# A change to a kernel

A Trainium2 kernel in Tile. Each change is traced through the code before it is run; then its result is given, and at the end why.

## The inputs

From the reference program:

~~~python
D_MODEL = 1024
BATCH = 1
SEQ = 2048
DEPTH = 1
DEC_BATCH = 1
DEC_SEQ = 32
PAST_LEN = 256
CHUNK = 64
BAND_CHUNKS = 8
A_WINDOW = BAND_CHUNKS * CHUNK
N_HEADS_A = 8
HEAD_DIM_A = 64
WIDTH_A = N_HEADS_A * HEAD_DIM_A
REL_CLIP = 256
N_HEADS_B = 4
KEY_DIM_B = 64
VAL_DIM_B = 128
WIDTH_BK = N_HEADS_B * KEY_DIM_B
WIDTH_BV = N_HEADS_B * VAL_DIM_B
GATE_RANK = 16
GATE_TAU = 16.0
GLA_BLOCK = 16
N_MEM = 256
N_HEADS_MEM = 4
HEAD_DIM_MEM = D_MODEL // N_HEADS_MEM
D_FF = -(-(8 * D_MODEL) // (3 * 256)) * 256
MIX_WIDTH = WIDTH_A + WIDTH_BV
IN_SIZES = (WIDTH_A, WIDTH_A, WIDTH_A, WIDTH_BK, WIDTH_BK, WIDTH_BV, GATE_RANK, WIDTH_BV)
IN_OFFSETS = tuple(int(v) for v in np.cumsum(IN_SIZES)[:-1])
IN_WIDTH = sum(IN_SIZES)
EPS = 1e-6
kernel_name = "hybrid_chunkband_gla_stream_step"
_drawn_inputs = setup_inputs
def setup_inputs(seed: int = 0) -> dict:
    key = jax.random.key(seed)
    ks = iter(jax.random.split(key, 40))
    nrm = lambda shape, scale: jax.random.normal(next(ks), shape, jnp.float32) * scale
    gain = lambda shape: 1.0 + nrm(shape, 0.05)
    a_keep = min(A_WINDOW, PAST_LEN)
    L = DEPTH
    return {
        "x_prompt": nrm((BATCH, SEQ, D_MODEL), 1.0),
        "x_sample": nrm((DEC_BATCH, DEC_SEQ, D_MODEL), 1.0),
        "mem_prompt": nrm((BATCH, N_MEM, D_MODEL), 1.0),
        "cache_a_k": nrm((L, DEC_BATCH, a_keep, N_HEADS_A, HEAD_DIM_A), 1.0),
        "cache_a_v": nrm((L, DEC_BATCH, a_keep, N_HEADS_A, HEAD_DIM_A), 1.0),
        "state_gla": nrm((L, DEC_BATCH, N_HEADS_B, KEY_DIM_B, VAL_DIM_B), 1.0),
        "cache_mem_k": nrm((L, DEC_BATCH, N_MEM, N_HEADS_MEM, HEAD_DIM_MEM), 1.0),
        "cache_mem_v": nrm((L, DEC_BATCH, N_MEM, N_HEADS_MEM, HEAD_DIM_MEM), 1.0),
        "g_pre_mix": gain((L, D_MODEL)),
        "w_in": nrm((L, D_MODEL, IN_WIDTH), D_MODEL ** -0.5),
        "rel_bias": nrm((L, N_HEADS_A, 2 * REL_CLIP + 1), 0.2),
        "w_alpha2": nrm((L, GATE_RANK, WIDTH_BK), GATE_RANK ** -0.5),
        "b_alpha": nrm((L, WIDTH_BK), 0.1),
        "g_gla_out": gain((L, WIDTH_BV)),
        "w_o": nrm((L, MIX_WIDTH, D_MODEL), MIX_WIDTH ** -0.5),
        "g_post_mix": gain((L, D_MODEL)),
        "g_pre_mem": gain((L, D_MODEL)),
        "g_mem": gain((L, D_MODEL)),
        "w_mq": nrm((L, D_MODEL, D_MODEL), D_MODEL ** -0.5),
        "w_mk": nrm((L, D_MODEL, D_MODEL), D_MODEL ** -0.5),
        "w_mv": nrm((L, D_MODEL, D_MODEL), D_MODEL ** -0.5),
        "w_mo": nrm((L, D_MODEL, D_MODEL), D_MODEL ** -0.5),
        "g_post_mem": gain((L, D_MODEL)),
        "g_pre_ffn": gain((L, D_MODEL)),
        "w_ffn_gate": nrm((L, D_MODEL, D_FF), D_MODEL ** -0.5),
        "w_ffn_up": nrm((L, D_MODEL, D_FF), D_MODEL ** -0.5),
        "w_ffn_down": nrm((L, D_FF, D_MODEL), D_FF ** -0.5),
        "g_post_ffn": gain((L, D_MODEL)),
    }
def setup_inputs(seed=0):
    import zlib
    import numpy as np
    out = dict(_drawn_inputs(seed))
    spreads = {}
    factors = {}
    for name, (base, spread) in spreads.items():
        noise = np.random.default_rng([zlib.crc32(name.encode()), seed]).standard_normal(out[name].shape)
        drawn = base * np.exp(spread * noise) if base else spread * noise
        out[name] = __import__('jax').numpy.asarray(drawn.astype(out[name].dtype))
    for name, factor in factors.items():
        out[name] = (out[name] * factor).astype(out[name].dtype)
    return out
~~~

## The kernel

This version passes the check below. Parts that the changes do not touch are left out, as marked.

~~~python
from contextlib import ExitStack
from functools import partial
import concourse.bass as bass
import concourse.tile as tile
from concourse import mybir
from concourse._compat import with_exitstack
F32 = mybir.dt.float32
F32R = mybir.dt.float32r
AF = mybir.ActivationFunctionType
ALU = mybir.AluOpType
AX = mybir.AxisListType
PSUM = bass.MemoryType.PSUM
DRAM = bass.MemoryType.DRAM
P = 128
D = 1024
KT = D // P
TP = 2048
TS = 32
T = TP + TS
HA = 8
HB = 4
NMEM = 256
DFF = 2816
NF = DFF // P
EPS = 1e-6
BIG = 1.0e30
def even_split(total, cap):
    n = -(-total // cap)
    base = (total // n) // 2 * 2
    out = [base] * n
    left = total - base * n
    i = 0
    while left > 0:
        out[i] += 2
        left -= 2
        i += 1
    return out
@with_exitstack
def encoder_step(ctx, tc, ins, outs):
    nc = tc.nc
    PE, ACT, DVE, POOL, SP = nc.tensor, nc.scalar, nc.vector, nc.gpsimd, nc.sync
    ACT.preload_act_table_set("natural_log_exp_and_others")
    cpool = ctx.enter_context(tc.tile_pool(name="cpool", bufs=1))
# ... lines 44 to 63 stand in the diff
            flip[0] += 1
            lo_eng = lo_set[0][flip[0] % len(lo_set[0])]
        lo_eng.tensor_tensor(out=lo, in0=src, in1=hi.bitcast(F32), op=ALU.subtract)
    def rstd_of(pool, ps_ap, n, count, name, bufs=2):
        r = pool.tile([P, n], F32, tag="rstd", name=name, bufs=bufs)
        ACT.activation(r, ps_ap, AF.Ln, bias=eps_t, scale=1.0 / count)
        ACT.activation(r, r, AF.Exp, scale=-0.5)
        return r
    def norm_fm(pool, pspool, xs, n, name, tag="dense"):
        acc = pool.tile([P, n], F32, tag="nacc", name=name + "_acc")
        for k in range(KT):
            if k == 0:
                ACT.activation(acc, xs[k], AF.Square)
            else:
                sq = pool.tile([P, n], F32, tag="nsq", name=f"{name}_sq{k}")
                ACT.activation(sq, xs[k], AF.Square)
                (POOL if k % 2 else DVE).tensor_tensor(out=acc, in0=acc, in1=sq, op=ALU.add)
        ps = pspool.tile([P, 512], F32, tag=tag, name=name + "_ps")
        PE.matmul(ps[:, :n], lhsT=ones, rhs=acc, start=True, stop=True)
        return rstd_of(pool, ps[:, :n], n, D, name + "_r")
    def apply_split(pool, xs, g, r, n, dst, name):
        for k in range(KT):
            hf = pool.tile([P, n], F32, tag="hf", name=f"{name}_hf{k}")
            DVE.scalar_tensor_tensor(out=hf, in0=xs[k], scalar=g[:, k : k + 1], in1=r, op0=ALU.mult, op1=ALU.mult)
            hi, lo = dst[k]
            split(hi, lo, hf, POOL)
    def w_piece(wp, src, name, lo_eng=None):
        kk, m = src.shape[1], src.shape[2]
        with tc.high_priority(offset=PRI):
            raw = wp.tile([P, 512], F32, tag="wraw", name=name + "_r")[:, : kk * m].rearrange("p (k m) -> p k m", k=kk)
            SP.dma_start(raw, src)
# ... lines 95 to 99 left out
    def load_w(wp, src, c0, width, name, lo_eng=None):
        kk = 512 // max(width, 128)
        res = []
        for k0 in range(0, KT, kk):
            v = src[k0 * P : (k0 + kk) * P, c0 : c0 + width].rearrange("(k p) m -> p k m", p=P)
# ... lines 105 to 107 left out
    def mm3(ps, parts, first=True, last=True):
# ... lines 109 to 111 left out
        for i, (a, b) in enumerate(seq):
            PE.matmul(ps, lhsT=a, rhs=b, start=first and i == 0, stop=last and i == len(seq) - 1)
    BLK = [(0, 512), (512, 512), (1024, 512), (1536, 544)]
    NB = len(BLK)
    x0d = [dpool.tile([D, n], F32, name=f"x0d{b}") for b, (_, n) in enumerate(BLK)]
    hd = [dpool.tile([D, n], F32, name=f"hd{b}") for b, (_, n) in enumerate(BLK)]
    qad = [[dpool.tile([P, n], F32, name=f"qad{b}_{c}") for c in range(4)] for b, (_, n) in enumerate(BLK)]
    kad = [[dpool.tile([P, 2, n], F32, name=f"kad{b}_{c}") for c in range(4)] for b, (_, n) in enumerate(BLK)]
    vad = [[dpool.tile([n, 256], F32, name=f"vad{b}_{c}") for c in range(2)] for b, (_, n) in enumerate(BLK)]
    qbd = [[dpool.tile([P, n], F32, name=f"qbd{b}_{c}") for c in range(2)] for b, (_, n) in enumerate(BLK)]
    kbd = [[dpool.tile([P, n], F32, name=f"kbd{b}_{c}") for c in range(2)] for b, (_, n) in enumerate(BLK)]
    glow = [dpool.tile([16, n], F32, name=f"glow{b}") for b, (_, n) in enumerate(BLK)]
    vrd = [[dpool.tile([n, 256], F32, name=f"vrd{b}_{c}") for c in range(4)] for b, (_, n) in enumerate(BLK)]
    od = [dpool.tile([D, n], F32, name=f"od{b}") for b, (_, n) in enumerate(BLK)]
    x1d = [dpool.tile([D, n], F32, name=f"x1d{b}") for b, (_, n) in enumerate(BLK)]
    h1d = [dpool.tile([D, n], F32, name=f"h1d{b}") for b, (_, n) in enumerate(BLK)]
    hmd = dpool.tile([D, NMEM], F32, name="hmd")
    mkd = dpool.tile([D, NMEM], F32, name="mkd")
    mvd = dpool.tile([NMEM, D], F32, name="mvd")
    CB = [(i * 416, 416) for i in range(5)]
    h2d = [dpool.tile([D, n], F32, name=f"h2d{b}") for b, (_, n) in enumerate(CB)]
    x2d = [dpool.tile([D, n], F32, name=f"x2d{b}") for b, (_, n) in enumerate(CB)]
    biasd = dpool.tile([HA, 768], F32, name="biasd")
    nbd = dpool.tile([HA, P, 640], F32, name="nbd")
    def pieces(blocks, t0, t1):
        res = []
        for b, (s, n) in enumerate(blocks):
            lo, hi = max(t0, s), min(t1, s + n)
            if lo < hi:
# ... lines 141 to 192 stand in the diff
                raw = sp.tile([P, 544], F32, tag="hr", name=f"{name}_r{k}")[:, :n]
                SP.dma_start(raw, src[k * P : (k + 1) * P, :])
                m_ = mp.tile([P, 2, 544], F32R, tag="mov", name=f"{name}_{k}")
                split(m_[:, 0, :n], m_[:, 1, :n], raw)
                mv.append(m_)
            return mv
        def split_k(ks, kraw):
            for e in range(2):
                own, oth = slice(e * 64, e * 64 + 64), slice(64 - e * 64, 128 - e * 64)
                ACT.copy(ks[own, e], kraw[own])
                DVE.tensor_tensor(out=ks[oth, e], in0=kraw[own], in1=ks[own, e].bitcast(F32), op=ALU.subtract)
        def proj(b, mv):
            s, n = BLK[b]
            chunks = even_split(n, 512)
            tiles = [(i * P, P) for i in range(n // P)] + ([(n // P * P, n % P)] if n % P else [])
            def fm(col, mw, dst, sc, name):
                w = load_w(wp, win, col, mw, name)
                st = sp.tile([P, 544], F32, tag="st", name=name + "_st")
                c0 = 0
                for ci, cn in enumerate(chunks):
                    ps = pd.tile([P, 512], F32, tag="dense", name=f"{name}_ps{ci}")
                    mm3(ps[:mw, :cn], [(w[k], (mv[k][:, 0, c0 : c0 + cn], mv[k][:, 1, c0 : c0 + cn])) for k in range(KT)])
                    if sc is None:
                        DVE.tensor_copy(st[:mw, c0 : c0 + cn], ps[:mw, :cn])
                    else:
                        ACT.mul(st[:mw, c0 : c0 + cn], ps[:mw, :cn], sc)
                    c0 += cn
                if dst is not None:
                    SP.dma_start(dst, st[:mw, :n])
                return st
            def k_out(st, cc):
                for j in range(5):
                    w_ = P if j < 4 else TS
                    pst = pd.tile([P, 512], F32, tag="dense", name=f"kst{cc}_{j}")
                    PE.transpose(pst[:w_, :P], st[:, j * P : j * P + w_], ident)
                    ko = sp.tile([P, 256], F32, tag="stt", name=f"ko{cc}_{j}")[:, :P]
                    DVE.tensor_copy(ko[:w_], pst[:w_, :P])
# ... lines 230 to 233 left out
            def tm(col, dst, name, out_c=None):
                w = load_w(wp, win, col, 256, name)
                for ti, (t, tn) in enumerate(tiles):
                    ps = pd.tile([P, 512], F32, tag="dense", name=f"{name}_ps{ti}")
                    mm3(ps[:tn, :256], [((mv[k][:, 0, t : t + tn], mv[k][:, 1, t : t + tn]), w[k]) for k in range(KT)])
                    st = sp.tile([P, 256], F32, tag="stt", name=f"{name}_st{ti}")
                    (ACT.copy if ti % 2 else DVE.tensor_copy)(st[:tn], ps[:tn, :256])
                    SP.dma_start(dst[t : t + tn], st[:tn])
                    if out_c is not None:
                        if tn == P:
                            SP.dma_start(outs["a_v_p"][0, 0].rearrange("t h d -> t (h d)")[t : t + P, out_c : out_c + 256], st)
                        else:
                            SP.dma_start(outs["a_v_s"][0, 0].rearrange("t h d -> t (h d)")[:, out_c : out_c + 256], st[:TS])
            last = b == NB - 1
            def keys(c):
                st = fm(512 + c * P, P, None, None, f"wka{b}_{c}")
                kst = sp.tile([P, 2, 544], F32R, tag="kst", name=f"ks{b}_{c}", bufs=1)
                split_k(kst[:, :, :n], st[:, :n])
                SP.dma_start(kad[b][c], kst[:, :, :n].bitcast(F32))
                if last:
                    k_out(st, c * P)
            items = []
            for half in range(2):
                for c in (2 * half, 2 * half + 1):
                    items.append(partial(fm, c * P, P, qad[b][c], -0.125, f"wqa{b}_{c}"))
                    items.append(partial(keys, c))
                items.append(partial(tm, 1024 + half * 256, vad[b][half], f"wva{b}_{half}", half * 256 if last else None))
            items.append(partial(fm, 2560, 16, glow[b], None, f"wg{b}"))
            for c in range(2):
                items.append(partial(fm, 1536 + c * P, P, qbd[b][c], 0.125, f"wqb{b}_{c}"))
                items.append(partial(fm, 1792 + c * P, P, kbd[b][c], None, f"wkb{b}_{c}"))
            for c in range(4):
                items.append(partial(tm, (2048, 2304, 2576, 2832)[c], vrd[b][c], f"wvr{b}_{c}"))
            return items
        tall = kp.tile([P, 9, P], F32R, name="tall")
        gmask = kp.tile([P, 7, 64], F32, name="gmask")
        at_p = [kp.tile([P, P], F32, name=f"at{h}") for h in range(HB)]
        for h in range(HB):
# ... lines 272 to 299 stand in the diff
            tall_g = xtile("tall_f1")
            SP.dma_start(tall_g[:, :P], ins["c_tall"][:, 8 * P :])
            DVE.tensor_copy(tall[:, 8], tall_g[:, :P])
            SP.dma_start(gmask.rearrange("p a b -> p (a b)"), ins["c_mask"])
            SP.dma_start(wal[:16], ins["w_alpha2"][0])
            SP.dma_start(wal[16:17], ins["b_alpha"])
            SP.dma_start(ggla, ins["g_gla_out"].broadcast_to([P, 512]))
        def soft_unit(halves, nb_view, nq, ncol, name):
            sb = up.tile([P, 640], F32, tag="sb", name=name + "_sb")
            mn = up.tile([P, 4], F32, tag="mn", name=name + "_mn")
            c0 = 0
            for i, ps in enumerate(halves):
                w = ps.shape[1]
                DVE.tensor_tensor_reduce(out=sb[:nq, c0 : c0 + w], in0=ps, in1=nb_view[:, c0 : c0 + w], scale=1.0, scalar=3.0e38 if i == 0 else mn[:nq, 3:4], op0=ALU.add, op1=ALU.min, accum_out=mn[:nq, 0:1] if i == len(halves) - 1 else mn[:nq, 3:4])
                c0 += w
            sbv = sb[:nq, :ncol]
            ACT.activation(sbv, sbv, AF.Exp, bias=mn[:nq, 0:1], scale=-1.0, accum_out=mn[:nq, 1:2])
            DVE.reciprocal(mn[:nq, 2:3], mn[:nq, 1:2])
            DVE.tensor_scalar(out=sbv, in0=sbv, scalar1=mn[:nq, 2:3], scalar2=None, op0=ALU.mult)
            return sb
        def split_q(qraw, n, name):
            qd = lp.tile([P, 2, 256], F32R, tag="qd", name=name)
            ql = lp.tile([P, 256], F32R, tag="ql", name=name + "_l")
            for e in range(2):
                own, oth = slice(e * 64, e * 64 + 64), slice(64 - e * 64, 128 - e * 64)
                ACT.copy(qd[own, e, :n], qraw[own, :n])
                ACT.copy(qd[oth, e, :n], qraw[own, :n])
                DVE.tensor_tensor(out=ql[own, :n], in0=qraw[own, :n], in1=qd[own, e, :n].bitcast(F32), op=ALU.subtract)
            return qd, ql
        def scores(ps_out, qd, ql, ks, e, q0, nq, k0, ncol):
            own = slice(e * 64, e * 64 + 64)
            PE.matmul(ps_out, lhsT=qd[:, e, q0 : q0 + nq], rhs=ks[:, e, k0 : k0 + ncol], start=True, stop=False)
            PE.matmul(ps_out, lhsT=ql[own, q0 : q0 + nq], rhs=ks[own, e, k0 : k0 + ncol], start=False, stop=True)
        def band_group(t0, c):
            tk0 = max(0, t0 - 4)
            qraw = lp.tile([P, 256], F32, tag="qraw", name=f"q{t0}_{c}")
            for b, lo, hi, off in pieces(BLK, t0 * P, t0 * P + 256):
                SP.dma_start(qraw[:, off : off + hi - lo], qad[b][c][:, lo:hi])
            ks = lp.tile([P, 2, 768], F32R, tag="ks", name=f"ks{t0}_{c}")
            v = lp.tile([P, 6, P], F32, tag="v", name=f"v{t0}_{c}")
            for b, lo, hi, off in pieces(BLK, tk0 * P, (t0 + 2) * P):
                SP.dma_start(ks[:, :, off : off + hi - lo].bitcast(F32), kad[b][c][:, :, lo:hi])
                SP.dma_start(v[:, off // P : (off + hi - lo) // P, :], vad[b][c // 2][lo:hi, (c % 2) * P : (c % 2) * P + P].rearrange("(j p) d -> p j d", p=P))
            nb = lp.tile([P, 2, 640], F32, tag="nb", name=f"nb{t0}_{c}")
            SP.dma_start(nb, nbd[2 * c : 2 * c + 2].rearrange("h p j -> p h j"))
            qd, ql = split_q(qraw, 256, f"qs{t0}_{c}")
            osb = lp.tile([P, 256], F32, tag="osb", name=f"o{t0}_{c}")
            for tt in range(2):
                t = t0 + tt
# ... lines 349 to 354 left out
                for e in range(2):
# ... lines 356 to 360 left out
                        ps = pb.tile([P, 512], F32, tag="band", name=f"s{t}_{h}_{j}")
# ... lines 362 to 364 left out
                    prt = up.tile([P, 5, P], F32, tag="prt", bufs=2, name=f"prt{t}_{h}")
# ... lines 366 to 378 left out
        def band_sample(c):
# ... lines 380 to 385 left out
            kc = up.tile([P, 640], F32, tag="sb", name=f"kc_{c}")[:, :256].rearrange("p (a b) -> p a b", a=2)
            SP.dma_start(kc, ins["cache_a_k"][0, 0].rearrange("(j p) h d -> p j (h d)", p=P)[:, :, c * P : (c + 1) * P])
            pst = pq.tile([P, 4, P], F32, tag="pt", name=f"kcp_{c}")
# ... lines 389 to 395 left out
            nb = lp.tile([P, 2, 640], F32, tag="nb", name=f"snb_{c}")
# ... lines 397 to 400 left out
            for e in range(2):
                h = 2 * c + e
                ps = pb.tile([P, 512], F32, tag="band", name=f"ss_{h}")
# ... lines 404 to 406 left out
                prt = up.tile([P, 5, P], F32, tag="prt", bufs=2, name=f"sprt_{h}")
# ... lines 408 to 437 left out
            zps = pm.tile([P, 512], F32, tag="gla", name=name + "_z")
# ... lines 439 to 454 left out
        def gla_mix(tk, n, st, name, kq, v, laR, sg):
# ... lines 456 to 462 left out
                    eps_ = pm.tile([P, 512], F32, tag="gla", name=f"{name}_e{f}{i0}")
# ... lines 464 to 478 left out
            for f in range(2):
                W = Ws[f]
                for e in range(2):
# ... lines 482 to 485 left out
                    sps = pm.tile([P, 8, 64], F32, tag="gla", name=f"{name}_s{h}")
# ... lines 487 to 497 left out
                    else:
                        for li in range(6):
                            lh, rh = (W[rs, 3 + li, :n], W[rs, 3 + li, :n]) if li < 5 else (kf[:, :n], qf[:, :n])
                            PE.matmul(sps[:n, li, :n], lhsT=lh, rhs=rh, start=True, stop=True)
                        DVE.tensor_tensor(out=ms[:n, 0:6, :n], in0=sps[:n, 0:6, :n], in1=gmask[:n, 1:7, :n], op=ALU.mult)
                        DVE.tensor_reduce(out=at[:n, :n], in_=ms[:n, 0:6, :n].rearrange("p a b -> p b a"), axis=AX.X, op=ALU.add)
            ops_ = pm.tile([P, 4, P], F32, tag="gla", name=f"{name}_o")
            for f in range(2):
                PE.matmul(ops_[:n, 2 * f : 2 * f + 2], lhsT=cqs[f][:, :n], rhs=st[:, f], start=True, stop=False)
                for h in (2 * f, 2 * f + 1):
                    PE.matmul(ops_[:n, h], lhsT=at_p[h][:n, :n], rhs=v[:n, h * P : (h + 1) * P], start=False, stop=h % 2 == 1)
            ob = gp.tile([P, 4, P], F32, tag="ob", name=name + "_ob")
            sm = gp.tile([P, 8], F32, tag="sm", name=name + "_sm")
            for h in range(4):
                ACT.activation(ob[:n, h], ops_[:n, h], AF.Square, accum_out=sm[:n, h : h + 1])
            ACT.activation(sm[:n, 4:8], sm[:n, 0:4], AF.Ln, bias=eps_t[:n], scale=1.0 / P)
            ACT.activation(sm[:n, 4:8], sm[:n, 4:8], AF.Exp, scale=-0.5)
            for h in range(4):
                DVE.scalar_tensor_tensor(out=ob[:n, h], in0=ops_[:n, h], scalar=sm[:n, 4 + h : 5 + h], in1=sg[:n, h * P : (h + 1) * P], op0=ALU.mult, op1=ALU.mult)
            tps = pm.tile([P, 4, P], F32, tag="gla", name=f"{name}_t")
            for f in range(2):
                PE.transpose(tps[:n, f, :], Ws[f][:, i_suf, :n], ident)
            kd = gp.tile([P, 2, P], F32, tag="kd", name=f"{name}_kd")
            ACT.copy(kd[:n], tps[:n, 0:2])
            for f in range(2):
                for e in range(2):
                    h = 2 * f + e
                    rs = slice(e * 64, e * 64 + 64)
                    PE.matmul(tps[rs, 2 + f, :], lhsT=kd[:n, f, rs], rhs=v[:n, h * P : (h + 1) * P], start=True, stop=True)
                for e in range(2):
                    rs = slice(e * 64, e * 64 + 64)
                    DVE.scalar_tensor_tensor(out=st[rs, f, e, :], in0=st[rs, f, e, :], scalar=Ws[f][rs, 0, n - 1 : n], in1=tps[rs, 2 + f, :], op0=ALU.mult, op1=ALU.add)
            tts = pm.tile([P, 4, P], F32, tag="gla", name=name + "_tt")
            for h in range(4):
                PE.transpose(tts[:, h, :n], ob[:n, h], ident[:n, :n])
            obT = gp.tile([P, 4, P], F32, tag="obT", name=name + "_obT")
            DVE.tensor_copy(obT[:, :, :n], tts[:, :, :n])
            SP.dma_start(od[b][512:1024, lo:hi].rearrange("(h p) n -> p h n", p=P), obT[:, :, :n])
        def states_out():
            for e in range(2):
                SP.dma_start(outs["gla_p"][0, 0].rearrange("(f e) d v -> e d f v", f=2)[e], state[e * 64 : e * 64 + 64, :, e, :])
                SP.dma_start(outs["gla_s"][0, 0].rearrange("(f e) d v -> e d f v", f=2)[e], state_s[e * 64 : e * 64 + 64, :, e, :])
        def attn(b):
            t0 = BLK[b][0] // P
            held = {}
            def gates(i):
                held[i] = gla_gates((t0 + i) * P, P, f"g{t0 + i}") if i < 4 else gla_gates(TP, TS, "gs")
            def mix(i):
                if i < 4:
# ... lines 547 to 582 stand in the diff
                for ci, cn in enumerate(chunks):
                    ps = pd.tile([P, 512], F32, tag="dense", name=f"wops{b}_{m}_{ci}")
# ... lines 585 to 607 stand in the diff
                    xr = sp.tile([P, 544], F32, tag="hr", name=f"x0r{b}_{k}")[:, :n]
                    SP.dma_start(xr, x0d[b][k * P : (k + 1) * P, :])
# ... lines 610 to 623 stand in the diff
            def first(tag):
                mv.clear()
                for k2 in range(KT // 2):
                    m_ = mp.tile([P, 2, 544], F32R, tag="mov", name=f"mm{tag}_{k2}")
                    for j in range(2):
                        raw = sp.tile([P, 544], F32, tag="hr", name=f"mm{tag}_r{k2}_{j}")[:, :NMEM]
                        SP.dma_start(raw, hmd[(2 * k2 + j) * P : (2 * k2 + j + 1) * P, :])
                        v = m_[:, :, j * NMEM : (j + 1) * NMEM]
                        split(v[:, 0], v[:, 1], raw)
                        mv.append(v)
            def key(m):
                w = load_w(wp, ins["w_mk"][0], m * P, P, f"wmk{m}")
                ps = pd.tile([P, 512], F32, tag="dense", name=f"mkps{m}")
                mm3(ps[:, :NMEM], [(w[k], (mv[k][:, 0, :NMEM], mv[k][:, 1, :NMEM])) for k in range(KT)])
                kf = sp.tile([P, 544], F32, tag="st", name=f"mkf{m}")
                DVE.tensor_copy(kf[:, :NMEM], ps[:, :NMEM])
                SP.dma_start(mkd[m * P : (m + 1) * P, :], kf[:, :NMEM])
                for j in range(2):
                    pst = pd.tile([P, 512], F32, tag="dense", name=f"mkt{m}_{j}")
                    PE.transpose(pst[:, :P], kf[:, j * P : (j + 1) * P], ident)
                    ko = sp.tile([P, 256], F32, tag="stt", name=f"mko{m}_{j}")[:, :P]
                    ACT.copy(ko, pst[:, :P])
                    SP.dma_start(outs["mem_k"][0, 0].rearrange("t h d -> t (h d)")[j * P : (j + 1) * P, m * P : (m + 1) * P], ko)
            def value(g4):
                w = load_w(wp, ins["w_mv"][0], g4 * 256, 256, f"wmv{g4}")
                for tt in range(2):
                    ps = pd.tile([P, 512], F32, tag="dense", name=f"mvps{g4}_{tt}")
                    mm3(ps[:, :256], [((mv[k][:, 0, tt * P : (tt + 1) * P], mv[k][:, 1, tt * P : (tt + 1) * P]), w[k]) for k in range(KT)])
                    vf = sp.tile([P, 256], F32, tag="stt", name=f"mvf{g4}_{tt}")
                    DVE.tensor_copy(vf, ps[:, :256])
                    SP.dma_start(mvd[tt * P : (tt + 1) * P, g4 * 256 : (g4 + 1) * 256], vf)
# ... lines 655 to 673 stand in the diff
            elif b == NB - 2:
                kv1, kv2 = mem_kv()
                o1, o2, fin = out_proj(0)
                dense = proj(b + 1, mvs[b + 1])
                dense = dense[:-2] + o1 + dense[-2:] + o2 + kv1[:1] + weave(fin, kv1[1:])
            else:
# ... lines 680 to 686 stand in the diff
    with ExitStack() as ph:
        np_ = ph.enter_context(tc.tile_pool(name="bn", bufs=2, **RW))
        mph = ph.enter_context(tc.tile_pool(name="bmh", bufs=10, **RW))
        sp = ph.enter_context(tc.tile_pool(name="bs", bufs=2, **RW))
        kv = ph.enter_context(tc.tile_pool(name="bkv", bufs=1, **RW))
        mp = ph.enter_context(tc.tile_pool(name="bmo", bufs=9, **RW))
        xp = ph.enter_context(tc.tile_pool(name="bx", bufs=16, **RW))
        pd = ph.enter_context(tc.tile_pool(name="bpd", bufs=3, space=PSUM, **RW))
        pt = ph.enter_context(tc.tile_pool(name="bpt", bufs=1, space=PSUM, **RW))
        ps_ = ph.enter_context(tc.tile_pool(name="bps", bufs=2, space=PSUM, **RW))
        pv_ = ph.enter_context(tc.tile_pool(name="bpv", bufs=1, space=PSUM, **RW))
        pn = ph.enter_context(tc.tile_pool(name="bpn", bufs=1, space=PSUM, **RW))
        kTp = kv.tile([P, 2, KT, NMEM], F32R, name="kTp")
        vTp = kv.tile([P, 2, 2, D], F32R, name="vTp")
        def load_kv():
            for q in range(4):
                raw = sp.tile([P, 2, NMEM], F32, tag="kvr", name=f"kr{q}")
                SP.dma_start(raw, mkd[q * 256 : (q + 1) * 256, :].rearrange("(m p) n -> p m n", p=P))
                split(kTp[:, 0, 2 * q : 2 * q + 2], kTp[:, 1, 2 * q : 2 * q + 2], raw)
            for q in range(4):
                raw = sp.tile([P, 2, NMEM], F32, tag="kvr", name=f"vr{q}")
                SP.dma_start(raw, mvd[:, q * 256 : (q + 1) * 256].rearrange("(t p) n -> p t n", p=P))
                split(vTp[:, 0, :, q * 256 : (q + 1) * 256], vTp[:, 1, :, q * 256 : (q + 1) * 256], raw)
        def mem_h(b):
            s, n = CB[b]
            mv = []
            for k in range(KT):
                raw = np_.tile([P, 416], F32, tag="hr", name=f"h1_{b}_{k}", bufs=3)
                for bb, lo, hi, off in pieces(BLK, s, s + n):
# ... lines 716 to 718 left out
                mv.append(m_)
            return mv
        def mem_attn(b, mv):
# ... lines 722 to 728 left out
            def queries(h):
                q2 = []
                qfs = []
                for j in range(2):
                    m = 2 * h + j
                    w = load_w(wp, ins["w_mq"][0], m * P, P, f"wmq{b}_{m}")
                    ps = pd.tile([P, 512], F32, tag="dense", name=f"mqps{b}_{m}")
# ... lines 736 to 743 left out
            def head(h, q2, qfs):
                if npr < n:
# ... lines 746 to 749 left out
                    pst = pt.tile([P, 2, NMEM], F32, tag="tr", name=f"kst{h}")
# ... lines 751 to 756 left out
                for qi, (q0, nq, who) in enumerate(qt):
# ... lines 758 to 763 left out
                    st = sp.tile([P, 4], F32, tag="st4", name=f"mst{b}_{h}_{qi}", bufs=4)
# ... lines 765 to 769 left out
                    pp = pt.tile([P, 4, P], F32, tag="tr", name=f"mpt{b}_{h}_{qi}")
# ... lines 771 to 798 left out
                ps = pd.tile([P, 512], F32, tag="dense", name=f"mops{b}_{m}")
# ... lines 800 to 808 left out
                DVE.scalar_tensor_tensor(out=y[k], in0=y[k], scalar=gains["g_post_mem"][:, k : k + 1], in1=r, op0=ALU.mult, op1=ALU.mult)
# ... lines 810 to 813 left out
                DVE.scalar_tensor_tensor(out=y[k], in0=y[k], scalar=gains["g_pre_ffn"][:, k : k + 1], in1=r, op0=ALU.mult, op1=ALU.mult)
                SP.dma_start(h2d[b][k * P : (k + 1) * P, :], y[k])
        mv = mem_h(0)
        load_kv()
        for b in range(len(CB)):
            mo = mem_attn(b, mv)
            if b + 1 < len(CB):
                mv = mem_h(b + 1)
            mem_out(b, mo)
    CF = [(0, (348, 348)), (696, (346, 346)), (1388, (346, 346))]
    with ExitStack() as ph:
        xp = ph.enter_context(tc.tile_pool(name="cx", bufs=4, **RW))
        mp2 = ph.enter_context(tc.tile_pool(name="cmX", bufs=8, **RW))
        sp = ph.enter_context(tc.tile_pool(name="cs", bufs=2, **RW))
        mp1 = ph.enter_context(tc.tile_pool(name="cm2", bufs=8, **RW))
        tp = ph.enter_context(tc.tile_pool(name="ct", bufs=2, **RW))
        pd = ph.enter_context(tc.tile_pool(name="cpd", bufs=5, space=PSUM, **RW))
        pt = ph.enter_context(tc.tile_pool(name="cpt", bufs=2, space=PSUM, **RW))
        pn = ph.enter_context(tc.tile_pool(name="cpn", bufs=1, space=PSUM, **RW))
        def ffn_h(b):
            s, chunks = CF[b]
            n = sum(chunks)
            mv = []
# ... lines 837 to 844 left out
        mv = ffn_h(0)
        for b, (s, chunks) in enumerate(CF):
            offs = [(0, chunks[0]), (chunks[0], chunks[1])]
            acc = [xp.tile([P, KT, 348], F32, tag="acc", name=f"acc{b}_{ci}") for ci in range(2)]
# ... lines 849 to 857 left out
                        pg = pd.tile([P, 512], F32, tag="dense", name=f"pg{b}_{f}_{ci}")
                        mm3(pg[:, :n], [(wg[k], rhs[k]) for k in range(KT)])
                        pu = pd.tile([P, 512], F32, tag="dense", name=f"pu{b}_{f}_{ci}")
# ... lines 861 to 876 left out
                        ps = pd.tile([P, 512], F32, tag="dense", name=f"pdn{b}_{g}_{m}_{ci}")
# ... lines 878 to 884 left out
            if b + 1 < len(CF):
                mv = mv_next
            for ci, (c0, n) in enumerate(offs):
# ... lines 888 to 893 left out
                    DVE.scalar_tensor_tensor(out=a[:, k, :n], in0=a[:, k, :n], scalar=gains["g_post_ffn"][:, k : k + 1], in1=r, op0=ALU.mult, op1=ALU.mult)
                    POOL.tensor_tensor(out=a[:, k, :n], in0=a[:, k, :n], in1=xr[:, :n], op=ALU.add)
                t = 0
                while t < n:
                    tn = min(P, n - t)
                    g0 = s + c0 + t
                    if g0 < TP:
                        tn = min(tn, TP - g0)
                    yo = tp.tile([P, D], F32, tag="yo", name=f"yo{b}_{ci}_{t}")
                    for hh in range(2):
                        pst = pt.tile([P, 4, P], F32, tag="tr", name=f"yt{b}_{ci}_{t}_{hh}")
# ... lines 905 to 937 left out
def kernel(**inputs):
# ... lines 939 to 944 left out
    arrays, ins, outs = {}, {}, {}
# ... lines 946 to 948 left out
    for name, a in host.items():
        arrays[f"in_{name}_dram"] = a
        ins[name] = nc.dram_tensor(f"in_{name}_dram", a.shape, _mybir.dt.from_np(a.dtype), kind="ExternalInput").ap()
    for i, (name, shape) in enumerate(_OUTS):
        outs[name] = nc.dram_tensor(f"out_{i}_dram", shape, F32, kind="ExternalOutput").ap()
# ... lines 954 to 957 left out
~~~

## The check

Each version is built for the chip and then run in the instruction-level simulator with its race detector on. The run must end, and the outputs must be finite and agree with the reference within bounds. A version can fail by a data race, a semaphore race, a deadlock, NaN or inf, wrong values, a read of memory that it has not written, or a refusal by the build. The simulator fills memory that was never written with NaN and refuses most reads of bytes that still belong to an earlier tile. Tile gives a tile its slot at its first write; tiles of one tag take their slots in the order in which the code first writes them, while other ready work may be reordered; a deadlock over slots is found when the kernel is built.

## Change 1, to the kernel above

~~~diff
--- before.py
+++ after.py
@@ -44,20 +44,21 @@
     wp = ctx.enter_context(tc.tile_pool(name="wpool", bufs=4))
     dpool = ctx.enter_context(tc.tile_pool(name="dpool", bufs=1, space=DRAM))
     RW = dict(reuse_waits="tile")
+    PRI = 4000
     ident = cpool.tile([P, P], F32, name="ident")
-    SP.dma_start(ident, ins["c_ident"])
+    with tc.high_priority(offset=2 * PRI):
+        SP.dma_start(ident, ins["c_ident"])
     ones = cpool.tile([P, P], F32, name="ones")
     DVE.memset(ones, 1.0)
     eps_t = cpool.tile([P, 1], F32, name="eps_t")
     DVE.memset(eps_t, EPS)
     gains = {}
-    for gname in ("g_pre_mix", "g_post_mix", "g_pre_mem", "g_mem", "g_post_mem", "g_pre_ffn", "g_post_ffn"):
+    def load_gain(gname):
         gt = cpool.tile([P, KT], F32, name=gname)
         SP.dma_start(gt, ins[gname][0].rearrange("(k p) -> p k", p=P))
         gains[gname] = gt
     flip = [0]
     lo_set = [[nc.gpsimd, nc.vector, nc.gpsimd]]
-    PRI = 4000
     def split(hi, lo, src, lo_eng=None):
         ACT.copy(hi, src)
         if lo_eng is None:
@@ -141,52 +142,64 @@
                 res.append((b, lo - s, hi - s, lo - t0))
         return res
     win = ins["w_in"][0]
+    def norm_tile(alloc, pspool, tag, rpool, src, tn, g, x_dst, h_dst, name, urgent=False):
+        xt = alloc(name + "_xt")
+        with tc.high_priority(offset=2 * PRI if urgent else 0):
+            SP.dma_start(xt[:tn], src)
+        xT = alloc(name + "_xT")[:, : KT * tn].rearrange("p (k n) -> p k n", k=KT)
+        for hh in range(2):
+            pst = pspool.tile([P, 4, P], F32, tag=tag, name=f"{name}_ps{hh}")
+            for j in range(4):
+                PE.transpose(pst[:, j, :tn], xt[:tn, (hh * 4 + j) * P : (hh * 4 + j + 1) * P], ident[:tn, :tn])
+            (ACT.copy if hh else DVE.tensor_copy)(xT[:, hh * 4 : hh * 4 + 4], pst[:, :, :tn])
+        if x_dst is not None:
+            SP.dma_start(x_dst.rearrange("(k p) n -> p k n", p=P), xT)
+        sq = xt[:, : KT * tn].rearrange("p (k n) -> p k n", k=KT)
+        ACT.activation(sq, xT, AF.Square)
+        DVE.tensor_tensor(out=sq[:, 0:4], in0=sq[:, 0:4], in1=sq[:, 4:8], op=ALU.add)
+        DVE.tensor_tensor(out=sq[:, 0:2], in0=sq[:, 0:2], in1=sq[:, 2:4], op=ALU.add)
+        DVE.tensor_tensor(out=sq[:, 0], in0=sq[:, 0], in1=sq[:, 1], op=ALU.add)
+        ps = pspool.tile([P, 512], F32, tag=tag, name=name + "_n")
+        PE.matmul(ps[:, :tn], lhsT=ones, rhs=sq[:, 0], start=True, stop=True)
+        r = rstd_of(rpool, ps[:, :tn], tn, D, name + "_r", 1)
+        for k in range(KT):
+            DVE.scalar_tensor_tensor(out=xT[:, k], in0=xT[:, k], scalar=g[:, k : k + 1], in1=r, op0=ALU.mult, op1=ALU.mult)
+        SP.dma_start(h_dst.rearrange("(k p) n -> p k n", p=P), xT)
     with ExitStack() as ph:
-        kp = ph.enter_context(tc.tile_pool(name="ac", bufs=1))
-        lp = ph.enter_context(tc.tile_pool(name="al", bufs=2))
-        up = ph.enter_context(tc.tile_pool(name="au", bufs=3))
-        gp = ph.enter_context(tc.tile_pool(name="ag", bufs=1))
-        mp = ph.enter_context(tc.tile_pool(name="am", bufs=10))
-        sp = ph.enter_context(tc.tile_pool(name="as", bufs=2))
-        xp = ph.enter_context(tc.tile_pool(name="ax", bufs=5))
-        pb = ph.enter_context(tc.tile_pool(name="apb", bufs=2, space=PSUM))
-        pq = ph.enter_context(tc.tile_pool(name="apq", bufs=1, space=PSUM))
-        po_ = ph.enter_context(tc.tile_pool(name="apo", bufs=1, space=PSUM))
-        pd = ph.enter_context(tc.tile_pool(name="apd", bufs=2, space=PSUM))
-        pm = ph.enter_context(tc.tile_pool(name="apm", bufs=2, space=PSUM))
+        ip = ph.enter_context(tc.tile_pool(name="ix", bufs=8))
+        ir = ph.enter_context(tc.tile_pool(name="ir", bufs=2))
+        ips = ph.enter_context(tc.tile_pool(name="ips", bufs=6, space=PSUM))
+        load_gain("g_pre_mix")
+        for t in range(BLK[0][1] // P):
+            norm_tile(lambda n: ip.tile([P, D], F32, tag="xi", name=n), ips, "tr", ir, ins["x_prompt"][0, t * P : (t + 1) * P, :], P, gains["g_pre_mix"], x0d[0][:, t * P : (t + 1) * P], hd[0][:, t * P : (t + 1) * P], f"h0_{t}", True)
+    with ExitStack() as ph:
+        lp = ph.enter_context(tc.tile_pool(name="al", bufs=2, **RW))
+        kp = ph.enter_context(tc.tile_pool(name="ac", bufs=1, **RW))
+        up = ph.enter_context(tc.tile_pool(name="au", bufs=3, **RW))
+        gp = ph.enter_context(tc.tile_pool(name="ag", bufs=1, **RW))
+        mp = ph.enter_context(tc.tile_pool(name="am", bufs=10, **RW))
+        sp = ph.enter_context(tc.tile_pool(name="as", bufs=2, **RW))
+        xp = ph.enter_context(tc.tile_pool(name="ax", bufs=5, **RW))
+        pb = ph.enter_context(tc.tile_pool(name="apb", bufs=2, space=PSUM, **RW))
+        pq = ph.enter_context(tc.tile_pool(name="apq", bufs=1, space=PSUM, **RW))
+        po_ = ph.enter_context(tc.tile_pool(name="apo", bufs=1, space=PSUM, **RW))
+        pd = ph.enter_context(tc.tile_pool(name="apd", bufs=2, space=PSUM, **RW))
+        pm = ph.enter_context(tc.tile_pool(name="apm", bufs=2, space=PSUM, **RW))
         def xtile(name):
             return xp.tile([P, 1088], F32, tag="xw", name=name)
-        def norm_tile(src, tn, g, x_dst, h_dst, name):
-            xt = xtile(name + "_xt")[:, :D]
-            SP.dma_start(xt[:tn], src)
-            xT = xtile(name + "_xT")[:, : KT * tn].rearrange("p (k n) -> p k n", k=KT)
-            for hh in range(2):
-                pst = pm.tile([P, 4, P], F32, tag="gla", name=f"{name}_ps{hh}")
-                for j in range(4):
-                    PE.transpose(pst[:, j, :tn], xt[:tn, (hh * 4 + j) * P : (hh * 4 + j + 1) * P], ident[:tn, :tn])
-                (ACT.copy if hh else DVE.tensor_copy)(xT[:, hh * 4 : hh * 4 + 4], pst[:, :, :tn])
-            if x_dst is not None:
-                SP.dma_start(x_dst.rearrange("(k p) n -> p k n", p=P), xT)
-            sq = xt[:, : KT * tn].rearrange("p (k n) -> p k n", k=KT)
-            ACT.activation(sq, xT, AF.Square)
-            DVE.tensor_tensor(out=sq[:, 0:4], in0=sq[:, 0:4], in1=sq[:, 4:8], op=ALU.add)
-            DVE.tensor_tensor(out=sq[:, 0:2], in0=sq[:, 0:2], in1=sq[:, 2:4], op=ALU.add)
-            DVE.tensor_tensor(out=sq[:, 0], in0=sq[:, 0], in1=sq[:, 1], op=ALU.add)
-            ps = pm.tile([P, 512], F32, tag="gla", name=name + "_n")
-            PE.matmul(ps[:, :tn], lhsT=ones, rhs=sq[:, 0], start=True, stop=True)
-            r = rstd_of(sp, ps[:, :tn], tn, D, name + "_r", 1)
-            for k in range(KT):
-                DVE.scalar_tensor_tensor(out=xT[:, k], in0=xT[:, k], scalar=g[:, k : k + 1], in1=r, op0=ALU.mult, op1=ALU.mult)
-            SP.dma_start(h_dst.rearrange("(k p) n -> p k n", p=P), xT)
+        def a_tile(name):
+            return xtile(name)[:, :D]
         def make_h(b):
             s, n = BLK[b]
+            items = []
             t = 0
             while t < n:
                 g0 = s + t
                 tn = P if g0 < TP else TS
                 src = ins["x_prompt"][0, g0 : g0 + tn, :] if g0 < TP else ins["x_sample"][0]
-                norm_tile(src, tn, gains["g_pre_mix"], x0d[b][:, t : t + tn], hd[b][:, t : t + tn], f"h{b}_{t}")
+                items.append(partial(norm_tile, a_tile, pm, "gla", sp, src, tn, gains["g_pre_mix"], x0d[b][:, t : t + tn], hd[b][:, t : t + tn], f"h{b}_{t}"))
                 t += tn
+            return items
         def load_mov(src, n, name):
             mv = []
             for k in range(KT):
@@ -272,28 +285,29 @@
             POOL.memset(at_p[h][64:128, 0:64], 0.0)
         wal = kp.tile([32, 256], F32, name="wal")
         ggla = kp.tile([P, 512], F32, name="ggla")
-        def mixer_consts():
+        anti = up.tile([P, P], F32, tag="prt", bufs=2, name="anti")
+        def bias_rows():
             rb = xtile("rb")[:HA, :768]
             SP.dma_start(rb[:, 383:767], ins["rel_rev"][:, 0:384])
             SP.dma_start(rb[:, 0:1], ins["rel_rev"][:, 0:1])
             DVE.tensor_copy(rb[:, 1:383], rb[:, 0:1].broadcast_to([HA, 382]))
             DVE.memset(rb[:, 767:768], 0.0)
             SP.dma_start(biasd, rb)
-            anti = up.tile([P, P], F32, tag="prt", bufs=2, name="anti")
             SP.dma_start(anti, ins["c_anti"])
-            for h in range(HA):
-                fl = xtile(f"fl{h}")
-                src = biasd[h : h + 1, 0:640]
-                src = bass.AP(tensor=src.tensor, offset=src.offset, ap=[[1, P], [1, 640]])
-                SP.dma_start(fl[:, :640], src)
-                nb = up.tile([P, 640], F32, tag="sb", name=f"nb{h}")
-                for j in range(2):
-                    ps = pb.tile([P, 512], F32, tag="band", name=f"flp{h}_{j}")
-                    PE.matmul(ps[:, :320], lhsT=anti, rhs=fl[:, j * 320 : j * 320 + 320], start=True, stop=True)
-                    ACT.mul(nb[:, j * 320 : j * 320 + 320], ps[:, :320], -1.0)
-                DVE.memset(nb[0:64, 576:640], BIG)
-                DVE.memset(nb[64:128, 0:64], BIG)
-                SP.dma_start(nbd[h], nb)
+        def bias_head(h):
+            fl = up.tile([P, 640], F32, tag="sb", name=f"fl{h}")
+            src = biasd[h : h + 1, 0:640]
+            src = bass.AP(tensor=src.tensor, offset=src.offset, ap=[[1, P], [1, 640]])
+            SP.dma_start(fl, src)
+            nb = up.tile([P, 640], F32, tag="sb", name=f"nb{h}")
+            for j in range(2):
+                ps = pb.tile([P, 512], F32, tag="band", name=f"flp{h}_{j}")
+                PE.matmul(ps[:, :320], lhsT=anti, rhs=fl[:, j * 320 : j * 320 + 320], start=True, stop=True)
+                ACT.mul(nb[:, j * 320 : j * 320 + 320], ps[:, :320], -1.0)
+            DVE.memset(nb[0:64, 576:640], BIG)
+            DVE.memset(nb[64:128, 0:64], BIG)
+            SP.dma_start(nbd[h], nb)
+        def gla_consts():
             tall_f = xtile("tall_f0")
             SP.dma_start(tall_f[:, : 8 * P], ins["c_tall"][:, : 8 * P])
             DVE.tensor_copy(tall[:, 0:8], tall_f[:, : 8 * P].rearrange("p (a b) -> p a b", a=8))
@@ -547,36 +561,50 @@
                     gla_mix((t0 + i) * P, P, state, f"g{t0 + i}", *held.pop(i))
                 else:
                     gla_mix(TP, TS, state_s, "gs", *held.pop(i))
-            ng = 5 if b == NB - 1 else 4
-            items = [partial(gates, 0)]
-            for i in range(8):
-                items.append(partial(band_group, t0 + 2 * (i // 4), i % 4))
-                if i % 2 == 1:
-                    if i // 2 + 1 < ng:
-                        items.append(partial(gates, i // 2 + 1))
-                    items.append(partial(mix, i // 2))
+            order = (0, 4, 1, 2, 3) if b == NB - 1 else (0, 1, 2, 3)
+            bands = [partial(band_group, t0 + 2 * (i // 4), i % 4) for i in range(8)]
             if b == NB - 1:
-                for c in range(2):
-                    items.append(partial(band_sample, c))
-                items.append(partial(mix, 4))
-                for c in range(2, 4):
-                    items.append(partial(band_sample, c))
+                for c in range(4):
+                    bands.insert(2 + 3 * c if c < 3 else 9, partial(band_sample, c))
+            items = [partial(gates, order[0])]
+            for i, o in enumerate(order):
+                items += bands[i * len(bands) // len(order) : (i + 1) * len(bands) // len(order)]
+                if i + 1 < len(order):
+                    items.append(partial(gates, order[i + 1]))
+                items.append(partial(mix, o))
+            if b == NB - 1:
                 items.append(states_out)
             return items
-        def weave(*lists):
-            todo = [((i + 0.5) / len(items), li, i, it) for li, items in enumerate(lists) for i, it in enumerate(items)]
+        def weave(*lists, lead=1.0):
+            todo = [((i + 0.5) / len(items) * (1.0 if li else lead), li, i, it) for li, items in enumerate(lists) for i, it in enumerate(items)]
             return [it for *_, it in sorted(todo, key=lambda x: x[:3])]
-        def merge(*lists):
-            for it in weave(*lists):
+        def merge(*lists, lead=1.0):
+            for it in weave(*lists, lead=lead):
                 it()
         def out_proj(b):
             s, n = BLK[b]
             chunks = even_split(n, 512)
-            mv, y, ys = [], [], []
+            mv, y, ys, accs = [], [], [], []
             def first():
                 mv.extend(load_mov(od[b], n, f"om{b}"))
                 y.extend(xtile(f"y1_{b}_{j}")[:, : 2 * n].rearrange("p (k n) -> p k n", k=2) for j in range(4))
                 ys.extend(y[k // 2][:, k % 2] for k in range(KT))
+                accs.append(xtile(f"acc1_{b}")[:, : 2 * n].rearrange("p (k n) -> p k n", k=2))
+            def square(k, name):
+                if k == 0:
+                    ACT.activation(accs[0][:, 0], ys[0], AF.Square)
+                else:
+                    sq = sp.tile([P, 544], F32, tag="st", name=f"{name}_{b}_{k}")[:, :n]
+                    ACT.activation(sq, ys[k], AF.Square)
+                    DVE.tensor_tensor(out=accs[0][:, 0], in0=accs[0][:, 0], in1=sq, op=ALU.add)
+            def rstd(name):
+                acc, c0 = accs[0], 0
+                for ci, cn in enumerate(chunks):
+                    ps = pm.tile([P, 512], F32, tag="gla", name=f"{name}_{b}_ps{ci}")
+                    PE.matmul(ps[:, :cn], lhsT=ones, rhs=acc[:, 0, c0 : c0 + cn], start=True, stop=True)
+                    ACT.activation(acc[:, 1, c0 : c0 + cn], ps[:, :cn], AF.Ln, bias=eps_t, scale=1.0 / D)
+                    c0 += cn
+                ACT.activation(acc[:, 1], acc[:, 1], AF.Exp, scale=-0.5)
             def tile_m(m):
                 w = load_w(wp, ins["w_o"][0], m * P, P, f"wo{b}_{m}")
                 c0 = 0
@@ -585,23 +613,7 @@
                     mm3(ps[:, :cn], [(w[k], (mv[k][:, 0, c0 : c0 + cn], mv[k][:, 1, c0 : c0 + cn])) for k in range(KT)])
                     (ACT.copy if m % 2 else DVE.tensor_copy)(ys[m][:, c0 : c0 + cn], ps[:, :cn])
                     c0 += cn
-            def ssq(acc, name):
-                ACT.activation(acc[:, 0], ys[0], AF.Square)
-                for k in range(1, KT):
-                    sq = sp.tile([P, 544], F32, tag="st", name=f"{name}{k}")[:, :n]
-                    ACT.activation(sq, ys[k], AF.Square)
-                    DVE.tensor_tensor(out=acc[:, 0], in0=acc[:, 0], in1=sq, op=ALU.add)
-                c0 = 0
-                for ci, cn in enumerate(chunks):
-                    ps = pm.tile([P, 512], F32, tag="gla", name=f"{name}ps{ci}")
-                    PE.matmul(ps[:, :cn], lhsT=ones, rhs=acc[:, 0, c0 : c0 + cn], start=True, stop=True)
-                    ACT.activation(acc[:, 1, c0 : c0 + cn], ps[:, :cn], AF.Ln, bias=eps_t, scale=1.0 / D)
-                    c0 += cn
-                ACT.activation(acc[:, 1], acc[:, 1], AF.Exp, scale=-0.5)
-            accs = []
-            def norm1():
-                accs.append(xtile(f"acc1_{b}")[:, : 2 * n].rearrange("p (k n) -> p k n", k=2))
-                ssq(accs[0], f"sqa_{b}_")
+                square(m, "sqa")
             def resid(j):
                 acc = accs[0]
                 for k in (2 * j, 2 * j + 1):
@@ -610,14 +622,13 @@
                     DVE.scalar_tensor_tensor(out=ys[k], in0=ys[k], scalar=gains["g_post_mix"][:, k : k + 1], in1=acc[:, 1], op0=ALU.mult, op1=ALU.mult)
                     POOL.tensor_tensor(out=ys[k], in0=ys[k], in1=xr, op=ALU.add)
                     SP.dma_start(x1d[b][k * P : (k + 1) * P, :], ys[k])
-            def norm2():
-                ssq(accs[0], f"sqb_{b}_")
+                    square(k, "sqb")
             def scale(j):
                 acc = accs[0]
                 for k in (2 * j, 2 * j + 1):
                     DVE.scalar_tensor_tensor(out=ys[k], in0=ys[k], scalar=gains["g_pre_mem"][:, k : k + 1], in1=acc[:, 1], op0=ALU.mult, op1=ALU.mult)
                     SP.dma_start(h1d[b][k * P : (k + 1) * P, :], ys[k])
-            fin = [norm1] + [partial(resid, j) for j in range(4)] + [norm2] + [partial(scale, j) for j in range(4)]
+            fin = [partial(rstd, "sqa")] + [partial(resid, j) for j in range(4)] + [partial(rstd, "sqb")] + [partial(scale, j) for j in range(4)]
             return [first], [partial(tile_m, m) for m in range(KT)], fin
         def mem_kv():
             mv = []
@@ -655,19 +666,20 @@
                     SP.dma_start(outs["mem_v"][0, 0].rearrange("t h d -> t (h d)")[tt * P : (tt + 1) * P, g4 * 256 : (g4 + 1) * 256], vf)
             return [partial(first, 0)] + [partial(key, m) for m in range(KT)], [partial(first, 1)] + [partial(value, g) for g in range(4)]
         mvs = {}
+        LEAD = (0.5, 0.5, 0.5, 0.5)
         def prefetch(b):
             mvs[b] = load_mov(hd[b], BLK[b][1], f"mv{b}")
-        make_h(0)
         prefetch(0)
-        make_h(1)
-        mixer_consts()
-        merge(proj(0, mvs[0]) + [partial(prefetch, 1)])
+        consts = [bias_rows] + [partial(bias_head, h) for h in range(HA)] + [gla_consts]
+        consts += [partial(load_gain, g) for g in ("g_post_mix", "g_pre_mem", "g_mem", "g_post_mem", "g_pre_ffn", "g_post_ffn")]
+        merge(proj(0, mvs[0]), consts + make_h(1))
+        prefetch(1)
         for b in range(NB):
             if b + 2 < NB:
-                make_h(b + 2)
+                merge(make_h(b + 2))
             if b == NB - 2:
                 for tt in range(2):
-                    norm_tile(ins["mem_prompt"][0, tt * P : (tt + 1) * P, :], P, gains["g_mem"], None, hmd[:, tt * P : (tt + 1) * P], f"hm{tt}")
+                    norm_tile(a_tile, pm, "gla", sp, ins["mem_prompt"][0, tt * P : (tt + 1) * P, :], P, gains["g_mem"], None, hmd[:, tt * P : (tt + 1) * P], f"hm{tt}")
             pre = [partial(prefetch, b + 2)] if b + 2 < NB else []
             if b < NB - 2:
                 dense = proj(b + 1, mvs[b + 1]) + pre
@@ -680,7 +692,7 @@
                 p1, p2, pfin = out_proj(1)
                 o1, o2, fin = out_proj(2)
                 dense = p1 + p2 + kv2[:1] + weave(pfin, kv2[1:]) + o1 + o2 + fin
-            merge(attn(b), dense)
+            merge(attn(b), dense, lead=LEAD[b])
         o1, o2, fin = out_proj(NB - 1)
         merge(o1 + o2 + fin)
     lo_set[0] = [POOL, DVE]
~~~

### Trace

1. Hunks, in order.
   - `PRI` moves up, the `ident` load gets `high_priority`, and the gain loop becomes `load_gain`.
   - `norm_tile` is hoisted with `alloc, pspool, tag, rpool`. A new first phase has pools `ix` (8), `ir` (2) and `ips` (6 PSUM) for block 0. The main phase pools gain `**RW`, and `al` comes before `ac`. `make_h` returns items.
   - `mixer_consts` becomes `bias_rows`, `bias_head(h)` and `gla_consts`. `anti` is declared outside, and `fl` moves from tag `xw` to `sb`.
   - `attn` gets a new item order, and `weave`/`merge` get `lead`.
   - `out_proj` takes its squares inside `tile_m` and `resid`, and `acc1` is created in `first`.
   - The driver has `LEAD`, merged constants and a new place for `make_h`.

2. First phase, slots. Each `norm_tile` takes two `xi` tiles, `xt` and `xT`, and `BLK[0][1] // P` is 4 trips, so 8 tiles go on `bufs=8`. Nothing reuses a slot. Could the hoisted `SP.dma_start(xt[:tn], src)` at `2 * PRI` wait on a slot held by later work? With 8 slots for 8 tiles it cannot. The tiles are [P, 1024] fp32, and `alloc(name + "_xT")[:, : KT * tn]` is 8*128 = 1024 wide, which fits.

3. First phase, PSUM. Tag `tr` holds [P,4,P] (2048 bytes) or [P,512] (2048 bytes), one bank each, 6 banks of 8. Three tiles per trip rotate, and each is read by a copy or the `Ln` activation within its own trip. Then the main phase's PSUM pools need 2+1+1+2+2 = 8 banks, after `ips` closes.

4. Does the `RW` mode on the main pools drop a wait against the non-RW `ix`, `ir` and `ips`? In the passing kernel, phase `b` pools with `RW` follow phase `a` pools without it, and phase `c` RW pools follow RW pools. Both transitions are therefore exercised there; here the pairings are non-RW to RW (init to a) and RW to RW (a to b). The occupants are ordinary tiles with traced readers, for example `xT` read last by the `h_dst` DMA. The printed lines show no untracked access.

5. Data of block 0. `hd[0]` columns t*128 for t = 0, 1, 2, 3 are written in the first phase, and `prefetch(0)` reads `hd[0]` afterwards through the same DRAM tile. All 512 columns are covered. `x0d[0]` is written too and is read in `resid` much later.

6. Gains. `load_gain("g_pre_mix")` precedes the first `gains["g_pre_mix"]`. The other six are loaded in the first merge. `gains["g_mem"]` is first evaluated at b == 2, and `g_post_mix` and `g_pre_mem` are evaluated inside `out_proj` items, first at b == 2. All keys exist by then. Is a tile of `cpool` created after other pools opened acceptable? `wpool` already creates `wraw` only inside later phases, so late creation in an outer pool is exercised.

7. First merge. `proj(0)` has 19 items (10 attention, 1 gate, 4 + 4). The other list has 1 + 8 + 1 + 6 + 4 = 20. `weave` keys rise with i inside a list, so `bias_rows` precedes every `bias_head`, and `gla_consts` follows. `make_h(1)` finishes inside the merge, then `prefetch(1)` reads `hd[1]`. `mov` has 10 slots: 8 of `mvs[0]` are freed when proj(0) finishes reading, and prefetch(1) comes later in the code.

8. `anti`. It is written by `SP.dma_start(anti, ins["c_anti"])` in `bias_rows` before the first `PE.matmul(ps[:, :320], lhsT=anti, ...)`. It holds one of two `prt` slots until h = 7. The next `prt` tile belongs to `band_group`, issued after this merge, so no cycle forms.

9. `fl` in tag `sb` (3 slots, 640 wide). fl0, nb0 and fl1 take slots; nb1 waits for fl0, whose readers are the two h=0 matmuls, already issued. h = 7 goes the same way. The DMA reads `biasd` with `[[1, P], [1, 640]]` from h*768: the last element is h*768 + 127 + 639 = h*768 + 766, inside the row. `rb` writes 0, 1..382, 383..766 and 767, all 768 columns, before `SP.dma_start(biasd, rb)`. The overlapping view keeps `src.tensor`, so it is the same DRAM tensor.

10. `make_h` through `partial`. The arguments `a_tile, pm, "gla", sp, src, tn, gain, x, h, name` match the signature. `a_tile` gives 1024 columns. For the sample, tn = 32, so the views are 256 columns, and `xt[:, :256]` is wholly overwritten by the `Square` before it is read; rows 32..127 are not read earlier. `high_priority(offset=0)` changes at most priority.

11. `lead=0.5`. Attention items of block b run at key up to 0.5. Their inputs `qad[b]`, `kad[b]`, `vad[b]` and the gate inputs come from `proj(b)`, complete in the previous merge. `od[b]` is consumed by `out_proj(0)` at b = 2, `out_proj(1)` and `(2)` at b = 3, and `out_proj(3)` at the end, always after `attn` of that block.

12. `attn` order, b = 3. Inserting at 2, 5, 8, 9 gives b0 b1 s0 b2 b3 s1 b4 b5 s2 s3 b6 b7, 12 items. Slices at 0, 2, 4, 7, 9, 12 cover all. Gates and mixes go g0, g4, m0, g1, m4, g2, m1, g3, m2, m3; each `held.pop` follows its gate. For b < 3, bounds 0, 2, 4, 6, 8 apply.

13. Does `mix(4)` ahead of prompt tiles 13 to 15 spoil shared state? It uses `state_s`, not `state`. It writes `at[:n, :n]` with n = 32, outside the zero quarter `[64:128, 0:64]`. The prompt-side writes of `at` are left out; they must refresh the rest per tile already, because each prompt tile has its own products. At most one gate ran ahead of a mix before; that stays so.

14. `out_proj`. y0 and `acc1` are first written in `tile_m(0)`, y1 at m = 2, y2 at 4, y3 at 6: five `xw` tiles on 5 slots. The next `xw` user in dense work is the next `out_proj`, after `fin`. Both `make_h(b + 2)` and the `hm` tiles are issued before the merge. Attention use of `xw` does not appear in the printed lines.

15. Sums. `square(0)` writes `acc[:, 0]`, and k = 1..7 add. In `tile_m` it follows the chunk loop, so all n columns of `ys[m]` exist (272 + 272 for block 3). `rstd` reads `acc[:, 0]` and fills `acc[:, 1]`. In `resid`, `square(k, "sqb")` rewrites `acc[:, 0]` while later resids read `acc[:, 1]`, which are disjoint halves. The squares use `ys[k]` after the residual add and before `scale`. The values equal the old ones.

16. Engines. The squares are ScalarE on SBUF, the adds VectorE in fp32, and Pool touches no PSUM, as the Trainium skill's PSUM page requires. `rstd` shares `gla` with the gates, but each of its banks is emptied at once.

17. Forecast. No fault survives. The riskiest new access is the reuse of init-phase memory by the RW pools, covered by traced tile readers. Next is `acc1` filling the fifth `xw` slot early, which closes because `fin` frees all five before the next user. A pass is expected, with the remaining doubt in the slot behaviour of left-out lines.

Verdict before the run: it passes the check (chance of passing: 83 in 100).

### Result

The version passed the check.

## Why change 1 passed

A near version produced NaN or inf:

~~~text
NonfiniteError: hd1_75 has 16384 nan elements, 25%
~~~

From that version to this one:

~~~diff
--- before.py
+++ after.py
@@ -673,5 +673,6 @@
         consts = [bias_rows] + [partial(bias_head, h) for h in range(HA)] + [gla_consts]
         consts += [partial(load_gain, g) for g in ("g_post_mix", "g_pre_mem", "g_mem", "g_post_mem", "g_pre_ffn", "g_post_ffn")]
-        merge(proj(0, mvs[0]) + [partial(prefetch, 1)], consts + make_h(1))
+        merge(proj(0, mvs[0]), consts + make_h(1))
+        prefetch(1)
         for b in range(NB):
             if b + 2 < NB:
~~~

The place most likely to break was the load of block 1. `make_h` now returns items, and `merge(proj(0, mvs[0]), consts + make_h(1))` interleaves them with the projection, so `hd[1]` is complete only when that merge ends. The line `prefetch(1)` after the merge keeps every write of `hd[1]` ahead of its reads in code order.

In the near version `prefetch(1)` was the last item of the first list, 19 + 1 = 20 items. The second list has 1 + 8 + 1 + 6 + 4 = 20. Both last items get the key 19.5/20 with `lead=1.0`. `sorted(..., key=lambda x: x[:3])` then breaks the tie by `li`, so list 0 goes first and the load is traced before the fourth `norm_tile`. Columns 384 to 511 of `hd[1]` are unwritten at that read. For one 128-row slice of 512 columns that is 128 * 128 = 16384 elements of 65536, which is the message's 25%.

The deciding rule comes from the code and the checker: dependencies follow the traced order, and memory never written holds NaN. The earlier kernel was protected by `make_h(1)` standing whole before its merge. That the first three tiles were present fits the same count.

The trace in hindsight. The forecast was right. Step 7 decided it: `make_h(1)` finishes inside the merge, "then `prefetch(1)` reads `hd[1]`". It counted 19 and 20 items correctly but did not work out what key a prefetch placed inside the list would get. Step 17 ranked RW memory reuse and `acc1` as the riskiest accesses and passed over this ordering, which the near run shows to be the sharp edge. Steps 13 and 14 rested partly on left-out lines, for the writes of `at` and for attention's use of `xw`. The pass settles both for the simulator, along with step 4's question about `reuse_waits="tile"`. It settles nothing for the chip.

To carry over. When straight-line producers become items of a weave, compute the sort keys of the last producer and of any consumer in another list, ties included, and check that every write of the DRAM tile is traced before its first read.
